# A change to a kernel

A Trainium2 kernel in raw Bass. Each change is traced through the code before it is run; then its result is given, and at the end why.

## The inputs

From the reference program:

~~~python
D_MODEL = 1024
BATCH = 1
SEQ = 256
DEPTH = 1
HEAD_DIM = 64
BLOCK = 128
DIL_PATTERNS = ((128, 1), (512, 4), (2048, 16))
N_DIL_GROUPS = 3
DIL_HEADS_PER_GROUP = 8
DIL_HEADS = N_DIL_GROUPS * DIL_HEADS_PER_GROUP
DIL_WIDTH = DIL_HEADS * HEAD_DIM
DIL_MERGED = DIL_HEADS_PER_GROUP * HEAD_DIM
SWA_WINDOW = 128
SWA_Q_HEADS = 16
SWA_KV_HEADS = 2
SWA_Q_WIDTH = SWA_Q_HEADS * HEAD_DIM
SWA_KV_WIDTH = SWA_KV_HEADS * HEAD_DIM
IN_WIDTHS = (DIL_WIDTH, DIL_WIDTH, DIL_WIDTH, SWA_Q_WIDTH, SWA_KV_WIDTH, SWA_KV_WIDTH, D_MODEL, D_MODEL)
IN_WIDTH = sum(IN_WIDTHS)
MOE_GROUPS = 4
EXPERTS_PER_GROUP = 8
N_EXPERTS = MOE_GROUPS * EXPERTS_PER_GROUP
TOP_K = 2
D_EXPERT = 512
RMS_EPS = 1e-6
DEPTH_2 = 2
N_EVEN = (DEPTH_2 + 1) // 2
N_ODD = DEPTH_2 // 2
POOL_DIM = D_MODEL // 2
POOL_WINDOWS = (2, 4, 8, 16)
N_POOL_GROUPS = len(POOL_WINDOWS)
POOL_GROUP_DIM = POOL_DIM // N_POOL_GROUPS
MLA_HEADS = 8
QK_NOPE_DIM = 64
QK_ROPE_DIM = 32
QK_DIM = QK_NOPE_DIM + QK_ROPE_DIM
def setup_inputs(seed=0):
    out = dict(first_inputs(seed))
    for name, value in second_inputs(seed + 1).items():
        if name != "x":
            out[name + "_2"] = value
    return out
def setup_inputs(seed=0):
    import zlib
    import numpy as np
    out = dict(_drawn_inputs(seed))
    spreads = {}
    factors = {'b_group': 5.099,
     'b_router': 3.162,
     'ev_norm_2': 4.15,
     'ev_pool_scale_2': 4.615,
     'ev_q_norm_2': 8.0,
     'ev_kv_norm_2': 8.0,
     'od_norm_2': 6.097,
     'od_b_rgate_2': 8.0,
     'od_b_igate_2': 8.0,
     'xa_norm_x_2': 8.0,
     'xa_norm_mem_2': 8.0,
     'ffn_norm_2': 3.079,
     'final_norm_2': 2.782}
    for name, (base, spread) in spreads.items():
        noise = np.random.default_rng([zlib.crc32(name.encode()), seed]).standard_normal(out[name].shape)
        drawn = base * np.exp(spread * noise) if base else spread * noise
        out[name] = __import__('jax').numpy.asarray(drawn.astype(out[name].dtype))
    for name, factor in factors.items():
        out[name] = (out[name] * factor).astype(out[name].dtype)
    return out
~~~

## The kernel

This version passes the check below. Parts that the changes do not touch are left out, as marked.

~~~python
from contextlib import ExitStack
from itertools import product
import numpy as np
import concourse.bass as bass
from concourse import mybir
F32 = mybir.dt.float32
F32R = mybir.dt.float32r
I32 = mybir.dt.int32
ALU = mybir.AluOpType
ACT = mybir.ActivationFunctionType
AX = mybir.AxisListType
P = 128
T = 256
D = 1024
DC = D // P
HD = 64
# ... lines 17 to 31 left out
D_FF = 2816
MLA_H, NOPE, ROPE, QK = 8, 64, 32, 96
XA_H, XA_HD = 4, 256
# ... lines 35 to 38 left out
HL = 3
UNIT = 2048
# ... lines 41 to 81 left out
def build(nc, t, out):
    with ExitStack() as ctx:
# ... lines 84 to 92 left out
        whi = [sb(f"whi{i}", [P, UNIT], F32R) for i in range(HL)]
        wlo = [sb(f"wlo{i}", [P, UNIT], F32R) for i in range(HL)]
        xh = sb("xh", [P, DC, T], F32R)
        xl = sb("xl", [P, DC, T], F32R)
        ah = sb("ah", [P, 4, T], F32R)
        al = sb("al", [P, 4, T], F32R)
# ... lines 99 to 106 left out
        ps = ctx.enter_context(nc.psum_tensor("ps", [P, 8, 512], F32))
        pat = c1[:, 0:1024].rearrange("p (g k) -> p g k", g=4)
        ident = c1[:, 1024:1152]
# ... lines 110 to 130 left out
        ks, vs = chunks(44 * T, 1), area(45 * T, 2, P)
# ... lines 132 to 134 left out
        row_no, before = route[:, 0:PAIRS_OUT], route[:, PAIRS_OUT:PAIRS_OUT + P]
# ... lines 136 to 153 left out
        both = area(58 * T + 960, SLOTS)
# ... lines 155 to 189 left out
        hi_ready, lo_ready, unit_used = sem("hi_ready"), sem("lo_ready"), sem("unit_used")
        lin_evac = [sem("lin_evac0"), sem("lin_evac1")]
# ... lines 192 to 198 left out
        h_ready, xh_ready, xl_ready = sem("h_ready"), sem("xh_ready"), sem("xl_ready")
# ... lines 200 to 202 left out
        att_scored, att_biased, att_max, att_exp, att_probs = (sem("att_scored"), sem("att_biased"), sem("att_max"),
                                                               sem("att_exp"), sem("att_probs"))
        third_scored = sem("third_scored")
        att_turned, att_pt, att_mixed, att_out = sem("att_turned"), sem("att_pt"), sem("att_mixed"), sem("att_out")
        def sems(names):
            return [sem(n) for n in names.split()]
# ... lines 209 to 239 left out
        def cut(w, kc, step, n=None):
# ... lines 241 to 271 left out
        u_kv = [[]]
# ... lines 273 to 285 left out
        u_pool = len(units)
        units.append((t["ev_pool_w_2"][0].rearrange("g p n -> p g n"), 4, P))
        memory_weights(7)
        u_evo = cut(t["ev_w_out_2"][0], DC, 256)
# ... lines 290 to 294 left out
            units.append((t[w][0].rearrange("h (k p) n -> p (h k) n", p=P), DC, 256))
        u_kv.append(cut(t["xa_w_kv_2"][1], DC, 256))
        u_odo = cut(t["od_w_out_2"][0], DC, 256)
        u_xa.append(second_attention(1))
        ffn.append(gated_ffn(1))
        trio0 = [0, ffn[0][1]]
        def wview(buf, u, kc, n):
            return buf[u % HL][:, 0:kc * n].rearrange("p (k n) -> p k n", k=kc)
        def usize(u):
            return units[u][1] * units[u][2] if units[u] else UNIT
        def score_bank(step, g):
            if step["kind"] == "dil":
                bank, at = 5 * step["head"], g * T
                if step["nk"] == P:
                    bank, at = step["head"], g * P
# ... lines 310 to 316 stand in the diff
        def gather_bank(c, low):
            return c if low else 4 + c % 4
        compact = nc.dram_tensor("compact_y", (WIDE, D), F32, kind="Internal").ap()
        def attention(kind, l=0):
            steps = []
            if kind == "dil":
                sl = slopes(24)
                for pair, qt, head in product(range(DIL_HEADS // 2), range(2), range(2)):
                        hh, lo = 2 * pair + head, HD * head
                        nk = P * (qt + 1)
                        sc, bi, pv = [], [], []
                        for g in range(3):
                            c = 4 * g + hh // 2
                            sc.append([(qd[lo:lo + HD, c, qt * P:qt * P + P], kd[lo:lo + HD, c, 0:nk])])
                            bi.append((g, float(sl[8 * g + hh]) * 8.0))
                            for kt in range(qt + 1):
                                pv.append((vd[:, kt, (8 * g + hh) * HD:(8 * g + hh + 1) * HD], g, kt))
                        steps.append(dict(nk=nk, qt=qt, scores=sc, bias=bi, merged=True, sink=None, scale=0.125,
                                          kind=kind, head=head, pv=[(lo, 0, pv)], last=hh % 2 == 1 and qt == 1,
                                          y=[qd[:, hh // 2, :]]))
            elif kind == "swa":
                sl = slopes(SWA_HEADS)
                for c in range(8):
                    for qt in range(2):
                        nk = P * (qt + 1)
                        sc, bi, pv = [], [], []
# ... lines 343 to 349 left out
                        steps.append(dict(nk=nk, qt=qt, scores=sc, bias=bi, merged=False, sink=2 * c, scale=0.125,
                                          kind=kind, pv=pv, last=qt == 1, y=[qs[:, c, :]]))
            elif kind == "mla":
                for c in range(4):
                    for qt in range(2):
                        nk = P * (qt + 1)
                        sc, pv = [], []
# ... lines 357 to 360 left out
                        steps.append(dict(nk=nk, qt=qt, scores=sc, bias="causal", merged=False, sink=None,
                                          kind=kind, scale=float(QK) ** -0.5, pv=pv, last=qt == 1, y=[my[:, c, :]]))
            else:
                for h in range(XA_H):
                    for qt in range(2):
                        sc = [[(xq[:, 2 * h + k, qt * P:qt * P + P], xk[:, 2 * h + k, :]) for k in range(2)]]
                        pv = [(0, k, [(xv[:, kt, (2 * h + k) * P:(2 * h + k + 1) * P], 0, kt) for kt in range(2)])
                              for k in range(2)]
                        steps.append(dict(nk=T, qt=qt, scores=sc, bias=None, merged=False, sink=None,
                                          kind=kind, scale=float(XA_HD) ** -0.5, pv=pv, last=qt == 1, by_key=l == 0,
# ... lines 371 to 379 left out
        ypool = chunks(38 * T, 4)
        mk, mv = chunks(8 * T, 8), area(25 * T, 2, 512)
        mq, my = chunks(54 * T, 8), chunks(29 * T, 4)
        xq, xk = chunks(8 * T, 8), chunks(0, 8)
        xv = area(16 * T, 2, 1024)
# ... lines 385 to 388 left out
        S = [scr[:, b * 768:(b + 1) * 768].rearrange("p (g k) -> p g k", g=3) for b in range(3)]
        PT_first = [x[:, 3 * b:3 * b + 3, :].rearrange("p c (b q) -> p (c b) q", q=P) for b in range(2)]
        PT_mla = [area((33 + 2 * b) * T, 4, P) for b in range(2)]
# ... lines 392 to 401 left out
        steps_m = attention("mla")
# ... lines 403 to 405 left out
        def _(sp):
# ... lines 407 to 447 left out
            def store(s, n, i=None):
# ... lines 449 to 451 left out
                sp.sem_inc(store_go, 1)
                if i is not None or s >= 1:
                    sp.wait_ge(y_stored, (0 if i is None else i * (16 * LOOP)) + 16 * s)
                    sp.sem_inc(store_go, 1)
# ... lines 456 to 497 left out
            def ffn_rows(l):
                w = t["ffn_w_down_2"][l]
                pairs = w[0:D_FF - 256].rearrange("(j b k p) n -> b j p k n", p=P, k=2, b=2)
# ... lines 501 to 526 left out
        def _(pe):
# ... lines 528 to 532 left out
            def weights_in(u, i=None, step=6):
                high_in(u, i, step)
                low_in(u, i, step)
            def high_first(o, blocks, u, i=None):
                fresh, st["fresh"] = st["fresh"], False
                high_in(u, i)
                for b, parts in enumerate(blocks):
                    for a, (wh, wl, h, l) in enumerate(parts):
                        if fresh and b == 0 and a % 2 == 0:
                            split_in()
                        nc.tensor.matmul(o[b], wh, h, start=b == 0 and a == 0, stop=False, skip_group_check=True)
                        nc.tensor.matmul(o[b], wh, l, start=False, stop=False, skip_group_check=True)
                low_in(u, i)
                for b, parts in enumerate(blocks):
                    for a, (wh, wl, h, l) in enumerate(parts):
                        mm = nc.tensor.matmul(o[b], wl, h, start=False,
                                              stop=b == len(blocks) - 1 and a == len(parts) - 1,
                                              skip_group_check=True)
                return mm
            def triple(o, parts, first=True, last=True, group=True):
                fresh, st["fresh"] = st["fresh"], False
                mm = None
                for a, (wh, wl, h, l) in enumerate(parts):
# ... lines 556 to 559 left out
                    mm = nc.tensor.matmul(o, wl, h, start=False, stop=last and a == len(parts) - 1,
                                          skip_group_check=not group)
                return mm
            def lin_bank():
                m = st["lin"]
                st["lin"] += 1
                if m >= 2:
                    pe.wait_ge(lin_evac[m % 2], m // 2)
                return ps[:, 6 + m % 2, :].rearrange("p (c t) -> p c t", c=2)
            def feature_unit(u, hsrc=None, lsrc=None, half=None, bank=None):
                hsrc, lsrc = hsrc or xh, lsrc or xl
                _, kc, n = units[u]
# ... lines 572 to 577 left out
                wh, wl = wview(whi, u, kc, n), wview(wlo, u, kc, n)
                if half is None:
                    widths = [min(P, n - at) for at in range(0, n, P)]
                    blocks = [[(wh[:, k, b * P:b * P + w], wl[:, k, b * P:b * P + w], hsrc[:, k, :], lsrc[:, k, :])
# ... lines 582 to 591 left out
            def fourth_unit(u, part):
                _, kc, n = units[u]
# ... lines 594 to 603 left out
            def token_unit(u, part=None, parts=1):
                _, kc, n = units[u]
                if not part:
                    st["bank"] = lin_bank()
                    high_in(u)
                o = st["bank"]
                wh, wl = wview(whi, u, kc, n), wview(wlo, u, kc, n)
                fresh, st["fresh"] = st["fresh"], False
                both = [(tt, k) for tt in range(2) for k in range(kc)]
                steps = [(p, tt, k) for p in range(2) for tt, k in both]
                if part is not None:
                    steps = steps[part * len(steps) // parts:(part + 1) * len(steps) // parts]
                for p, tt, k in steps:
                    h, l = xh[:, k, tt * P:tt * P + P], xl[:, k, tt * P:tt * P + P]
                    if p == 0:
                        if fresh and tt == 0 and k % 2 == 0:
                            split_in()
                        nc.tensor.matmul(o[:, tt, 0:n], h, wh[:, k, :], start=tt == 0 and k == 0, stop=False,
                                         skip_group_check=True)
                        nc.tensor.matmul(o[:, tt, 0:n], l, wh[:, k, :], start=False, stop=False, skip_group_check=True)
                        continue
                    if tt == 0 and k == 0:
                        low_in(u)
                    mm = nc.tensor.matmul(o[:, tt, 0:n], h, wl[:, k, :], start=False, stop=tt == 1 and k == kc - 1,
                                          skip_group_check=True)
                if part is None or part == parts - 1:
                    mm.then_inc(unit_used, 1)
            def squares(k, c, at=0, bank=5, both=False, col=0):
                st["sq"] += 1
                pe.wait_ge(sq_ready, st["sq"])
                for a in range(k, min(k + 2, c) if both else k + 1):
                    mm = nc.tensor.matmul(ps[:, bank, col:col + T], ones[:], hbuf[:, at + a, :], start=a == 0,
                                          stop=k + 2 >= c and (a > k or not both))
                if k + 2 >= c:
                    mm.then_inc(ss_ready, 1)
# ... lines 639 to 642 left out
            def residual(us, bank=5, h=None, l=None):
                for a, u in enumerate(us):
                    feature_unit(u, h, l)
                    if a >= 1:
                        squares(2 * a - 2, DC, bank=bank)
# ... lines 648 to 677 left out
            def split_in():
                st["xl"] += 1
                pe.wait_ge(xl_ready, st["xl"])
            def all_out():
                for b in range(2):
                    pe.wait_ge(lin_evac[b], (st["lin"] + 1 - b) // 2)
# ... lines 684 to 711 left out
                        mm = nc.tensor.matmul(ps[lo:lo + w, 4 + y % 2, k * T + step["qt"] * P:k * T + step["qt"] * P + P],
                                              v, PT[s % 2][:, g * per + kt, :], start=a == 0, stop=a == len(pv) - 1)
# ... lines 714 to 716 left out
            def attend(steps, PT, between=None):
                base = st["step"]
                score(base, steps[0])
                score(base + 1, steps[1])
                for a, step in enumerate(steps):
                    s = base + a
                    if between:
                        between(a)
                    if a + 2 < len(steps):
                        score(s + 2, steps[a + 2])
                    turn(s, step)
                    if a >= 1:
                        mix(s - 1, steps[a - 1], PT)
                mix(base + len(steps) - 1, steps[-1], PT)
                st["step"] += len(steps)
# ... lines 732 to 829 left out
            def experts(p0):
# ... lines 831 to 893 left out
                def down(half, u, m, i=None):
                    add = 0 if i is None else i * LOOP
                    first, last = passes(m)[0], passes(m)[-1]
                    wh, wl = wview(whi, u, 2, D), wview(wlo, u, 2, D)
                    w = P if m < HEAVY else SLOTS
                    def rows_by(src, weights, start=False, stop=False):
                        for s in passes(m):
                            for n in range(2):
                                o, cols = ps[0:w, 4 + 2 * (s - first) + n, :], slice(512 * n, 512 * n + 512)
# ... lines 903 to 964 left out
            wh, wl = wview(whi, 0, DC, 256), wview(wlo, 0, DC, 256)
            for k in range(DC):
# ... lines 967 to 972 left out
                for b in range(2):
                    cols = slice(b * P, b * P + P)
                    nc.tensor.matmul(o[:, b, :], wh[:, k, cols], xh[:, k, :], start=b == 0 and k == 0, stop=False,
                                     skip_group_check=True)
                    nc.tensor.matmul(o[:, b, :], wh[:, k, cols], xl[:, k, :], start=False, stop=False,
                                     skip_group_check=True)
# ... lines 979 to 993 left out
            wh, wl = wview(whi, u, DC, 256), wview(wlo, u, DC, 256)
# ... lines 995 to 1033 left out
            mm.then_inc(h_ready, 1)
# ... lines 1035 to 1089 left out
            wh, wl = wview(whi, u_qup, 2, 768), wview(wlo, u_qup, 2, 768)
# ... lines 1091 to 1111 left out
            wh, wl = wview(whi, u_kvup, 1, 1024), wview(wlo, u_kvup, 1, 1024)
            for h in range(MLA_H):
                mm = triple(ps[0:NOPE, h // 2, (h % 2) * T:(h % 2 + 1) * T],
                            [(wh[:, 0, h * P:h * P + NOPE], wl[:, 0, h * P:h * P + NOPE], ah[:, 2, :], al[:, 2, :])])
            mm.then_inc(mk_mm, 1)
            vh = wh[:, 0, :].rearrange("p (h n) -> p h n", h=MLA_H)[:, :, NOPE:P]
            vl = wl[:, 0, :].rearrange("p (h n) -> p h n", h=MLA_H)[:, :, NOPE:P]
            for tt in range(2):
                o = ps[:, 4 + tt, :].rearrange("p (h n) -> p h n", h=MLA_H)
                h, l = ah[:, 2, tt * P:tt * P + P], al[:, 2, tt * P:tt * P + P]
                nc.tensor.matmul(o, h, vh, start=True, stop=False)
                nc.tensor.matmul(o, l, vh, start=False, stop=False)
                mm = nc.tensor.matmul(o, h, vl, start=False, stop=True)
            mm.then_inc(unit_used, 1)
            memory_unit(0, 6)
            split_in()
            weights_in(u_pool)
            wh, wl = wview(whi, u_pool, 4, P), wview(wlo, u_pool, 4, P)
            for half in range(2):
                o = lin_bank()
                for b in range(2):
                    g = 2 * half + b
                    mm = triple(o[:, b, :], [(wh[:, g, :], wl[:, g, :], ah[:, g, :], al[:, g, :])])
            mm.then_inc(unit_used, 1)
            pe.wait_ge(mq_turned, 1)
# ... lines 1137 to 1148 stand in the diff
                def out_of(m):
                    pe.wait_ge(lin_evac[m % 2], m // 2 + 1)
                def scores(h):
                    if h >= 1:
                        pe.wait_ge(att_biased, base + 2 * h)
                    for step in steps_x[l][2 * h:2 * h + 2]:
                        for a, (q, k) in enumerate(step["scores"][0]):
                            mm = nc.tensor.matmul(score_bank(step, 0), q, k, start=a == 0, stop=a == 1)
                    mm.then_inc(att_scored, 2)
                def turns(h):
                    pe.wait_ge(att_pt, base + 2 * h)
                    for qt in range(2):
                        s = base + 2 * h + qt
                        pe.wait_ge(att_probs, s + 1)
                        for kt in range(2):
                            mm = nc.tensor.transpose(ps[:, 2 + qt, kt * P:kt * P + P],
                                                     S[s % 3][:, 0, kt * P:kt * P + P], ident)
                        mm.then_inc(att_turned, 1)
                def mixes(h):
                    pe.wait_ge(att_pt, base + 2 * h + 2)
# ... lines 1169 to 1176 left out
                    mm.then_inc(att_mixed, 2)
                def both_some(o, ks):
                    for n, u in enumerate(uo[0:2]):
# ... lines 1180 to 1183 left out
                        wh, wl = wview(whi, u, DC, 256), wview(wlo, u, DC, 256)
                        for b in range(2):
                            for k in ks:
                                cols = slice(b * P, b * P + P)
                                nc.tensor.matmul(o[n][:, b, :], wh[:, k, cols], xh[:, k, :], start=b == 0 and k == 0,
                                                 stop=False, skip_group_check=True)
                                nc.tensor.matmul(o[n][:, b, :], wh[:, k, cols], xl[:, k, :], start=False, stop=False,
                                                 skip_group_check=True)
# ... lines 1192 to 1230 left out
            for a in range(2):
                u = u_rg + a
                weights_in(u)
                wh, wl = wview(whi, u, DC, 256), wview(wlo, u, DC, 256)
# ... lines 1235 to 1256 left out
        def _(act):
            st = dict(hi=0, lin=0, step=0, split=0, want=0, norm=0, sums=0, top=moe)
            def hi(u, i=None, step=6):
# ... lines 1260 to 1264 left out
                nc.scalar.activation(whi[u % HL][:, 0:n], raw[u % RAW][:, 0:n], ACT.Copy).then_inc(hi_ready, 1)
            def ahead(u):
                while st["hi"] < min(u + HL, st["top"]):
                    hi(st["hi"])
                    st["hi"] += 1
            def split_high(src, dst, used=None):
                st["split"] += 1
                st["want"] += 1
                act.wait_ge(h_ready, st["want"])
                if used is not None:
                    act.wait_ge(unit_used, used)
                nc.scalar.activation(dst, src, ACT.Copy).then_inc(xh_ready, 1)
# ... lines 1277 to 1282 left out
            def high_pair(a, gain, high):
                for c in (2 * a, 2 * a + 1):
                    last = nc.scalar.activation(high[:, c, :], x[:, c, :], ACT.Copy, scale=vcol(gain, c))
                last.then_inc(xh_ready, 1)
            def residual(us, gain, high):
                for a, u in enumerate(us):
                    ahead(u)
                    m = st["lin"]
                    act.wait_ge(lin_evac[m % 2], m // 2 + 1)
                    high_pair(a, gain, high)
                    st["lin"] += 1
# ... lines 1294 to 1314 left out
            def evac(u, m, dst, func=ACT.Copy):
                act.wait_ge(unit_used, u + 1)
                nc.scalar.activation(dst, ps[:, 6 + m % 2, :].rearrange("p (c t) -> p c t", c=2),
                                     func).then_inc(lin_evac[m % 2], 1)
            def stage(us, tokens=None):
                for a, u in enumerate(us):
                    ahead(u)
                    m = st["lin"]
                    if tokens and m % 2 == 0:
# ... lines 1324 to 1328 left out
                        last.then_inc(lin_evac[0], 1)
                    st["lin"] += 1
            def exps(s, step):
                act.wait_ge(att_max, s + 1)
                b, nk = s % 3, step["nk"]
                n = len(step["scores"])
                if step["sink"] is not None:
                    for g in range(2):
                        nc.scalar.activation(sm[:, b, 12 + g:13 + g],
                                             sink_row[:, step["sink"] + g:step["sink"] + g + 1],
                                             ACT.Exp, bias=sm[:, b, 3 + g:4 + g])
                if step["merged"]:
                    last = nc.scalar.activation(S[b][:, 0:n, 0:nk], S[b][:, 0:n, 0:nk], ACT.Exp,
                                                bias=sm[:, b, 3:4], scale=step["scale"], accum_out=sm[:, b, 6:7])
                else:
                    for g in range(n):
                        last = nc.scalar.activation(S[b][:, g, 0:nk], S[b][:, g, 0:nk], ACT.Exp,
                                                    bias=sm[:, b, 3 + g:4 + g], scale=step["scale"],
                                                    accum_out=sm[:, b, 6 + g:7 + g])
                last.then_inc(att_exp, 1)
            def copy_turned(s, step, PT):
                act.wait_ge(att_turned, s + 1)
# ... lines 1351 to 1357 stand in the diff
                    last = nc.scalar.activation(PT[s % 2][:, 4:n, :],
                                                ps[:, 3, 0:(n - 4) * P].rearrange("p (b q) -> p b q", q=P), ACT.Copy)
                last.then_inc(att_pt, 1)
            def attend(steps, PT, between=None):
                base = st["step"]
                exps(base, steps[0])
                for a, step in enumerate(steps):
                    if a + 1 < len(steps):
                        exps(base + a + 1, steps[a + 1])
                    copy_turned(base + a, step, PT)
                    if between:
                        between(a)
                st["step"] += len(steps)
            def attend_two(PT, between):
                n = len(steps_a)
                exps(0, steps_a[0])
                exps(1, steps_a[1])
                for s in range(0, n, 2):
                    copy_turned(s, steps_a[s], PT)
                    copy_turned(s + 1, steps_a[s + 1], PT)
# ... lines 1378 to 1383 left out
            def experts(p0):
                def gathered(c):
                    act.wait_ge(gath_mm, c + 1 if c < 4 else c + 5)
                    nc.scalar.activation(xc_h[:, c, 0:PAIRS_OUT], ps[:, gather_bank(c, False), :], ACT.Copy).then_inc(gath_h, 1)
# ... lines 1388 to 1390 left out
                def window(s, m, row):
                    w = P if m < HEAVY else SLOTS
                    nc.scalar.activation(got_h[s % 2][:, :, 0:w], xc_h[:, :, bass.ds(row, w)],
                                         ACT.Copy).then_inc(win_h, 1)
# ... lines 1395 to 1400 left out
                def up_out(u, s, i=None):
                    act.wait_ge(unit_used, (0 if i is None else i * (6 * LOOP)) + u)
                    nc.scalar.activation(hid[s % 2], ps[:, 2 + s % 2, :], ACT.Copy).then_inc(pair_out, 1)
# ... lines 1404 to 1406 left out
                def y_there(u, m, i=None):
                    act.wait_ge(unit_used, (0 if i is None else i * (6 * LOOP)) + u)
                    first, w = passes(m)[0], P if m < HEAVY else SLOTS
                    for s in passes(m):
# ... lines 1411 to 1413 left out
                        nc.scalar.activation(y_out[s % 2][0:w, :], ps[0:w, at:at + 2, :].rearrange("p b n -> p (b n)"),
                                             ACT.Copy).then_inc(r_y, 1)
                def hidden_high(m, i=None):
                    add, first = 0 if i is None else i * LOOP, passes(m)[0]
                    if m >= HEAVY:
                        act.wait_ge(r_hid, add + first + 1)
                        nc.scalar.activation(hid_h[first % 2][:, :, 0:SLOTS],
                                             hid[first % 2][:, 0:256].rearrange("p (k s) -> p k s", k=4),
                                             ACT.Copy).then_inc(r_hid_h, 1)
                        return
                    for s in passes(m):
                        act.wait_ge(r_hid_mm, add + s + 1)
                        nc.scalar.activation(hid_h[s % 2], ps[:, 6 + s - first, :].rearrange("p (k s) -> p k s", k=4),
                                             ACT.Copy).then_inc(r_hid_h, 1)
# ... lines 1428 to 1503 left out
                for a in range(4):
                    for c in (2 * a, 2 * a + 1):
                        last = nc.scalar.activation(xh[:, c, :], mem[:, c, :], ACT.Copy, scale=vcol("xa_m0", c))
                    last.then_inc(xh_ready, 1)
# ... lines 1508 to 1513 left out
            def y_scale(tt):
                act.wait_ge(y_landed[2 * tt], 16)
                first = y_back[:, 2 * tt, :]
                nc.scalar.activation(first, first, ACT.Copy, scale=gates[:, tt, 0:1]).then_inc(y_scaled, 1)
            def gated(p0, n, trio):
# ... lines 1519 to 1521 left out
                def high(j, ready, used=None, i=None):
# ... lines 1523 to 1525 left out
                    nc.scalar.activation(ah[:, 2 * (j % 2):2 * (j % 2) + 2, :],
                                         hid[j % 2].rearrange("p (c t) -> p c t", c=2), ACT.Copy).then_inc(ah_ready, 1)
# ... lines 1528 to 1562 left out
            for q in range(4):
                act.wait_ge(first_landed[q], 16)
                nc.scalar.activation(whi[0][:, 512 * q:512 * q + 512], raw[0][:, 512 * q:512 * q + 512],
                                     ACT.Copy).then_inc(first_hi if q < 3 else hi_ready, 1)
# ... lines 1567 to 1606 left out
            act.wait_ge(h_ready, st["want"] + 1)
# ... lines 1608 to 1613 left out
            last.then_inc(xh_ready, 1)
            experts(moe)
            def memory_out(l, a):
                u = u_kv[l][a]
                ahead(u)
                evac(u, st["lin"], xk[:, 2 * a:2 * a + 2, :] if a < 4 else xv[:, :, (a - 4) * 256:(a - 3) * 256])
                st["lin"] += 1
# ... lines 1621 to 1632 left out
            for b in range(4):
# ... lines 1634 to 1637 left out
                last.then_inc(xh_ready, 1)
# ... lines 1639 to 1653 left out
            act.wait_ge(h_ready, st["want"])
            for c in range(2):
                last = nc.scalar.activation(ah[:, c, :], lat[:, c, :], ACT.Copy, scale=vcol("q_norm", c))
            last.then_inc(xh_ready, 1)
# ... lines 1658 to 1674 left out
            nc.scalar.activation(mq[0:QK, :, :], ps[0:QK, 0:4, :].rearrange("p b (c t) -> p (b c) t", c=2),
                                 ACT.Copy).then_inc(mq_there, 1)
            memory_out(0, 5)
            ahead(u_kvup)
            act.wait_ge(mk_mm, 1)
            nc.scalar.activation(mk[0:NOPE, :, :], ps[0:NOPE, 0:4, :].rearrange("p b (c t) -> p (b c) t", c=2),
                                 ACT.Copy).then_inc(mk_there, 1)
            split_high(ypool, ah[:], u_kvup + 1)
            memory_out(0, 6)
            ahead(u_pool)
            act.wait_ge(unit_used, u_pool + 1)
            for half in range(2):
                m = st["lin"] + half
                for b in range(2):
                    last = nc.scalar.activation(ypool[:, 2 * half + b, :],
                                                ps[:, 6 + m % 2, b * T:b * T + T], ACT.Identity,
# ... lines 1691 to 1703 stand in the diff
                base = st["step"]
                def exps_of(h):
                    for a in (2 * h, 2 * h + 1):
                        exps(base + a, steps_x[l][a])
                def copies_of(h):
                    for a in (2 * h, 2 * h + 1):
                        copy_turned(base + a, steps_x[l][a], PT_later)
                def out_high(h):
                    act.wait_ge(att_mixed, base + 2 * h + 2)
                    nc.scalar.activation(xh[:, 2 * h:2 * h + 2, :], ps[:, 4 + h % 2, :].rearrange("p (c t) -> p c t", c=2),
                                         ACT.Copy).then_inc(xh_ready, 1)
                    st["split"] += 1
                ahead(uq[0])
                root()
# ... lines 1718 to 1748 left out
            for a in range(4):
                ahead(u_od[4 + a] if a < 3 else u_rg)
                m = st["lin"]
                act.wait_ge(lin_evac[m % 2], m // 2 + 1)
# ... lines 1753 to 1798 left out
        def _(dve):
# ... lines 1800 to 1805 left out
            def lo(u, i=None, step=6):
# ... lines 1807 to 1810 left out
                v.tensor_tensor(wlo[u % HL][:, 0:n], raw[u % RAW][:, 0:n], whi[u % HL][:, 0:n].bitcast(F32),
                                ALU.subtract).then_inc(lo_ready, 1)
            def ahead(u):
                while st["lo"] < min(u + HL, st["top"]):
                    lo(st["lo"])
                    st["lo"] += 1
            def split_low(src, high, low, used=None):
                st["split"] += 1
                dve.wait_ge(xh_ready, st["split"])
                if used is not None:
                    dve.wait_ge(unit_used, used)
                v.tensor_tensor(low, src, high.bitcast(F32), ALU.subtract).then_inc(xl_ready, 1)
            def low_pair(a, gain, high, low):
                st["split"] += 1
                dve.wait_ge(xh_ready, st["split"])
# ... lines 1826 to 1828 left out
                last.then_inc(xl_ready, 1)
# ... lines 1830 to 1838 left out
            def norm(src, c, width, gain, dst=None, squared=False, done=None, at=0, bank=5, between=None,
# ... lines 1840 to 1846 left out
                to = hbuf if dst is None else dst
                high, low = parts or (xh, xl)
                for k in range(at, at + c, 2):
                    last = scaled(to, src, k, min(k + 2, at + c), gain, rstd[:], k - at)
                    if dst is None:
                        last.then_inc(h_ready, 1)
# ... lines 1853 to 1859 left out
            def root(width, to, bank=5, col=0):
# ... lines 1861 to 1863 left out
                v.reciprocal(to, to).then_inc(ms_ready, 1)
# ... lines 1865 to 1896 left out
            def all_out():
                for b in range(2):
                    dve.wait_ge(lin_evac[b], (st["lin"] + 1 - b) // 2)
# ... lines 1900 to 1909 left out
            def residual(us, gain):
                for a, u in enumerate(us):
                    ahead(u)
                    m = st["lin"]
                    dve.wait_ge(unit_used, u + 1)
                    v.tensor_tensor(x[:, 2 * a:2 * a + 2, :], bank(m), x[:, 2 * a:2 * a + 2, :],
                                    ALU.add).then_inc(lin_evac[m % 2], 1)
                    dve.wait_ge(lin_evac[m % 2], m // 2 + 1)
                    square(x, 2 * a, 2 * a + 2)
                    low_pair(a, gain, xb_h, xb_l)
                    st["lin"] += 1
                all_out()
# ... lines 1922 to 1926 left out
            def bias_max(s, step):
# ... lines 1928 to 1930 left out
                b, nk, n = s % 3, step["nk"], len(step["scores"])
# ... lines 1932 to 1959 left out
            def probs(s, step):
                dve.wait_ge(att_exp, s + 1)
                b, nk, n = s % 3, step["nk"], len(step["scores"])
                k = 1 if step["merged"] else n
                if step["sink"] is not None:
                    link(v.tensor_tensor(sm[:, b, 6:6 + k], sm[:, b, 6:6 + k], sm[:, b, 12:12 + k], ALU.add))
                link(v.reciprocal(sm[:, b, 9:9 + k], sm[:, b, 6:6 + k]))
                if step["merged"]:
                    last = v.tensor_scalar(S[b][:, 0:n, 0:nk], S[b][:, 0:n, 0:nk], sm[:, b, 9:10], None, ALU.mult)
                else:
                    for g in range(n):
                        if step.get("by_key"):
                            last = v.scalar_tensor_tensor(out=S[b][:, g, 0:nk], in0=S[b][:, g, 0:nk],
                                                          scalar=sm[:, b, 9 + g:10 + g], in1=mem_rstd,
                                                          op0=ALU.mult, op1=ALU.mult)
                        else:
                            last = v.tensor_scalar(S[b][:, g, 0:nk], S[b][:, g, 0:nk], sm[:, b, 9 + g:10 + g], None,
                                                   ALU.mult)
                last.then_inc(att_probs, 1)
            def attend(steps, y_of, between=None):
                base = st["step"]
                def out(a):
                    step = steps[a]
                    if step["last"]:
                        dve.wait_ge(att_mixed, base + a + 1)
                        w = len(step["y"])
                        v.tensor_copy(y_of(st["yk"], w), ps[:, 4 + st["y"] % 2, 0:w * T].rearrange("p (c t) -> p c t",
                                                                                    c=w)).then_inc(att_out, 1)
                        st["y"] += 1
                        st["yk"] += w
                st["yk"] = 0
                bias_max(base, steps[0])
                bias_max(base + 1, steps[1])
                for a, step in enumerate(steps):
                    probs(base + a, step)
                    if a >= 2:
                        out(a - 2)
                    if a + 2 < len(steps):
                        bias_max(base + a + 2, steps[a + 2])
                    if between:
                        between(a)
                out(len(steps) - 2)
                out(len(steps) - 1)
                dve.wait_ge(att_out, st["y"])
                st["step"] += len(steps)
# ... lines 2005 to 2234 left out
            for q in range(4):
# ... lines 2236 to 2239 left out
                cols = slice(512 * q, 512 * q + 512)
# ... lines 2241 to 2343 left out
            v.tensor_tensor(col(23), col(22), col(20), ALU.subtract).then_inc(route_two, 1)
# ... lines 2345 to 2373 left out
            v.tensor_tensor(both, ident[:, 0:SLOTS], ident[:, SLOTS:], ALU.add).then_inc(both_set, 1)
# ... lines 2375 to 2382 left out
            dve.wait_ge(xh_ready, st["split"])
# ... lines 2384 to 2388 left out
            last.then_inc(xl_ready, 1)
# ... lines 2390 to 2398 left out
            def fold(to, done):
                link(v.tensor_tensor(to[:, 0:4, :], to[:, 0:4, :], to[:, 4:8, :], ALU.add))
                link(v.tensor_tensor(to[:, 0:2, :], to[:, 0:2, :], to[:, 2:4, :], ALU.add))
                v.tensor_tensor(to[:, 0, :], to[:, 0, :], to[:, 1, :], ALU.add).then_inc(done, 1)
# ... lines 2403 to 2411 left out
            def ev_low(b):
                st["split"] += 1
                dve.wait_ge(xh_ready, st["split"])
# ... lines 2415 to 2417 left out
                last.then_inc(xl_ready, 1)
# ... lines 2419 to 2442 left out
            v.tensor_tensor(lat[:, 0:2, :], ev_bank(0), rstd_two, ALU.mult).then_inc(h_ready, 1)
# ... lines 2444 to 2449 left out
            dve.wait_ge(xh_ready, st["split"])
# ... lines 2451 to 2453 left out
            last.then_inc(xl_ready, 1)
# ... lines 2455 to 2467 left out
            dve.sem_inc(pool_in, 1)
# ... lines 2469 to 2472 left out
            dve.sem_inc(kr_there, 1)
            v.scalar_tensor_tensor(out=kv_scaled[:, 0, :], in0=lat[:, 2, :], scalar=vcol("kv_norm", 0), in1=kv_rstd,
                                   op0=ALU.mult, op1=ALU.mult).then_inc(h_ready, 1)
# ... lines 2476 to 2492 left out
                            ALU.mult).then_inc(mq_read, 1)
            dve.wait_ge(mq_read, 1)
            ahead(u_kv[0][5])
            v.tensor_tensor(mq[0:QK, :, :], mq[0:QK, :, :], hbuf[0:QK, :, :], ALU.add).then_inc(mq_turned, 1)
            dve.wait_ge(first_root, 1)
            scaled(x, x, 0, DC, "g_final", first_rstd)
            dve.wait_ge(pooled_there, 1)
            dve.sem_inc(h_ready, 1)
            dve.wait_ge(unit_used, u_kvup + 1)
            v.tensor_copy(mv, ps[:, 4:6, :]).then_inc(kv_out, 1)
            ahead(u_kvup)
            split_low(ypool, ah[:], al[:], u_kvup + 1)
            ahead(u_kv[0][6])
            st["lin"] += 3
# ... lines 2507 to 2524 stand in the diff
                base = st["step"]
                def biased_of(h):
                    for a in (2 * h, 2 * h + 1):
                        bias_max(base + a, steps_x[l][a])
                def probs_of(h):
                    for a in (2 * h, 2 * h + 1):
                        probs(base + a, steps_x[l][a])
                def query_out(h):
                    scaled_out(uq[h], xq[:, 2 * h:2 * h + 2, :])
                def out_low(h):
                    st["split"] += 1
                    dve.wait_ge(xh_ready, st["split"])
                    two = slice(2 * h, 2 * h + 2)
                    v.tensor_tensor(xl[:, two, :], ps[:, 4 + h % 2, :].rearrange("p (c t) -> p c t", c=2),
                                    xh[:, two, :].bitcast(F32), ALU.subtract).then_inc(xl_ready, 1)
# ... lines 2540 to 2568 left out
            for a in range(4):
# ... lines 2570 to 2572 left out
                v.tensor_tensor(lxb[:, 2 * a:2 * a + 2, 4:], bank(m), rstd_two, ALU.mult).then_inc(lin_evac[m % 2], 1)
                st["lin"] += 1
                dve.wait_ge(lin_evac[m % 2], m // 2 + 1)
# ... lines 2576 to 2585 left out
                dve.sem_inc(h_ready, 1)
# ... lines 2587 to 2596 left out
            dve.sem_inc(h_ready, 4)
# ... lines 2598 to 2619 left out
            dve.sem_inc(h_ready, 4)
# ... lines 2621 to 2629 left out
        def _(pool):
            pool.wait_ge(att_mixed, len(steps_a))
# ... lines 2632 to 2672 left out
            pool.sem_inc(angles, 1)
# ... lines 2674 to 2684 left out
            pool.sem_inc(pooled_there, 1)
# ... lines 2686 to 2699 left out
def kernel(**inputs):
# ... lines 2701 to 2711 left out
    cols = {"g_mix": a["g_mix"], "g_ffn": a["g_ffn"], "g_final": a["g_final"], "ev_norm": a["ev_norm_2"],
# ... lines 2713 to 2727 left out
~~~

## The check

Each version is built for the chip and then run in the instruction-level simulator with its race detector on. The run must end, and the outputs must be finite and agree with the reference within bounds. A version can fail by a data race, a semaphore race, a deadlock, NaN or inf, wrong values, a read of memory that it has not written, or a refusal by the build. The simulator fills memory that was never written with NaN and refuses most reads of bytes that still belong to an earlier tile.

## Change 1, to the kernel above

~~~diff
--- before.py
+++ after.py
@@ -310,7 +310,7 @@
                 elif g == 2:
                     bank, at = 1, step["head"] * T
             else:
-                bank, at = g, step["qt"] * T if step["kind"] == "swa" else 0
+                bank, at = g, step["qt"] * T if step["kind"] != "xa" else 0
                 if step["kind"] == "xa":
                     bank = step["qt"]
             return ps[:, bank, at:at + step["nk"]]
@@ -1137,12 +1137,96 @@
             pe.wait_ge(mk_there, 1)
             pe.wait_ge(mk_rope_there, 1)
             pe.wait_ge(kv_out, 1)
-            def memory_between(a):
-                if a < 4:
-                    token_unit(u_kv[0][7], a, 4)
-            attend(steps_m, PT_mla, memory_between)
-            st["fresh"] = True
-            residual(u_evo)
+            base, splits = st["step"], st["xl"]
+            pairs = len(steps_m) // 2
+            def scores_m(c):
+                pe.wait_ge(att_biased, base + 2 * c)
+                for step in steps_m[2 * c:2 * c + 2]:
+                    for g, ((q, k),) in enumerate(step["scores"]):
+                        mm = nc.tensor.matmul(score_bank(step, g), q, k, start=True, stop=True)
+                    mm.then_inc(att_scored, 1)
+            def turns_m(c):
+                pe.wait_ge(att_pt, base + 2 * c)
+                for qt in range(2):
+                    n = base + 2 * c + qt
+                    pe.wait_ge(att_probs, n + 1)
+                    for g in range(2):
+                        for kt in range(qt + 1):
+                            at = (g * (qt + 1) + kt) * P
+                            mm = nc.tensor.transpose(ps[:, 2 + qt, at:at + P], S[n % 3][:, g, kt * P:kt * P + P], ident)
+                    mm.then_inc(att_turned, 1)
+            def mixes_m(c):
+                pe.wait_ge(att_pt, base + 2 * c + 2)
+                if c >= 2:
+                    pe.wait_ge(xl_ready, splits + c)
+                for qt, step in enumerate(steps_m[2 * c:2 * c + 2]):
+                    for at, _, pv in step["pv"]:
+                        for a, (val, g, kt) in enumerate(pv):
+                            mm = nc.tensor.matmul(ps[at:at + HD, 4 + c % 2, qt * P:qt * P + P], val,
+                                                  PT_mla[qt][:, g * (qt + 1) + kt, :], start=a == 0, stop=a == qt)
+                mm.then_inc(att_mixed, 2)
+            def evo_in(k):
+                return (xh[:, k, :], xl[:, k, :]) if k < 4 else (ah[:, k - 4, :], al[:, k - 4, :])
+            def evo_some(n, ks):
+                u = u_evo[n]
+                if ks[0] == 0:
+                    weights_in(u)
+                wh, wl = wview(whi, u, DC, 256), wview(wlo, u, DC, 256)
+                for b in range(2):
+                    for k in ks:
+                        cols, (h, low) = slice(b * P, b * P + P), evo_in(k)
+                        nc.tensor.matmul(o[n][:, b, :], wh[:, k, cols], h, start=b == 0 and k == 0, stop=False,
+                                         skip_group_check=True)
+                        nc.tensor.matmul(o[n][:, b, :], wh[:, k, cols], low, start=False, stop=False,
+                                         skip_group_check=True)
+                        mm = nc.tensor.matmul(o[n][:, b, :], wl[:, k, cols], h, start=False, stop=b == 1 and k == 7,
+                                              skip_group_check=True)
+                if ks[-1] == 7:
+                    mm.then_inc(unit_used, 1)
+            def evo_unit(u):
+                wh, wl = wview(whi, u, DC, 256), wview(wlo, u, DC, 256)
+                to = lin_bank()
+                blocks = [[(wh[:, k, b * P:b * P + P], wl[:, k, b * P:b * P + P], *evo_in(k)) for k in range(DC)]
+                          for b in range(2)]
+                high_first([to[:, b, :] for b in range(2)], blocks, u).then_inc(unit_used, 1)
+            scores_m(0)
+            token_unit(u_kv[0][7], 0, 4)
+            token_unit(u_kv[0][7], 1, 4)
+            scores_m(1)
+            token_unit(u_kv[0][7], 2, 4)
+            turns_m(0)
+            token_unit(u_kv[0][7], 3, 4)
+            mixes_m(0)
+            scores_m(2)
+            turns_m(1)
+            o = [lin_bank(), lin_bank()]
+            split_in()
+            evo_some(0, (0, 1))
+            mixes_m(1)
+            scores_m(3)
+            turns_m(2)
+            evo_some(0, (2, 3))
+            mixes_m(2)
+            turns_m(3)
+            evo_some(1, (0, 1, 2, 3))
+            split_in()
+            evo_some(0, (4,))
+            mixes_m(3)
+            split_in()
+            evo_some(0, (5,))
+            evo_some(1, (4, 5))
+            split_in()
+            evo_some(0, (6,))
+            evo_some(1, (6,))
+            split_in()
+            evo_some(0, (7,))
+            evo_some(1, (7,))
+            st["step"] += len(steps_m)
+            squares(0, DC)
+            evo_unit(u_evo[2])
+            squares(2, DC)
+            evo_unit(u_evo[3])
+            squares(4, DC)
             def cross(l):
                 uq, uo = u_xa[l]
                 base, first = st["step"], st["lin"]
@@ -1351,7 +1435,7 @@
                 if s >= 2:
                     act.wait_ge(att_mixed, s - 1)
                 n = len(step["scores"]) * step["nk"] // P
-                bank = 2 + step["qt"] if step["kind"] == "xa" else 2
+                bank = 2 + step["qt"] if step["kind"] in ("xa", "mla") else 2
                 last = nc.scalar.activation(PT[s % 2][:, 0:min(n, 4), :],
                                             ps[:, bank, 0:min(n, 4) * P].rearrange("p (b q) -> p b q", q=P), ACT.Copy)
                 if n > 4:
@@ -1691,13 +1775,37 @@
                                                 scale=vcol("pool_scale", 2 * half + b))
                 last.then_inc(lin_evac[m % 2], 1)
             st["lin"] += 2
-            def memory_last(a):
-                if a == 4:
-                    memory_out(0, 7)
-            attend(steps_m, PT_mla, memory_last)
-            for src, at in ((ypool, 0), (my, 4)):
-                for k in (0, 2):
-                    split_high(src[:, k:k + 2, :], xh[:, at + k:at + k + 2, :], u_kv[0][-1] + 1)
+            base, pool_last = st["step"], st["lin"] - 1
+            def exps_m(c):
+                for a in (2 * c, 2 * c + 1):
+                    exps(base + a, steps_m[a])
+            def copies_m(c):
+                for a in (2 * c, 2 * c + 1):
+                    copy_turned(base + a, steps_m[a], PT_mla)
+            def high_m(c):
+                st["split"] += 1
+                act.wait_ge(att_mixed, base + 2 * c + 2)
+                nc.scalar.activation(ah[:, c, :], ps[:, 4 + c % 2, 0:T], ACT.Copy).then_inc(xh_ready, 1)
+            exps_m(0)
+            ahead(u_kv[0][7])
+            copies_m(0)
+            exps_m(1)
+            evac(u_kv[0][7], st["lin"], xv[:, :, 768:1024])
+            st["lin"] += 1
+            for m in (pool_last - 1, pool_last):
+                act.wait_ge(lin_evac[m % 2], m // 2 + 1)
+            nc.scalar.activation(xh[:, 0:4, :], ypool, ACT.Copy).then_inc(xh_ready, 1)
+            st["split"] += 1
+            copies_m(1)
+            high_m(0)
+            exps_m(2)
+            copies_m(2)
+            high_m(1)
+            exps_m(3)
+            copies_m(3)
+            high_m(2)
+            high_m(3)
+            st["step"] += len(steps_m)
             residual(u_evo, "xa_x0", xb_h)
             def cross(l):
                 uq, uo = u_xa[l]
@@ -2507,18 +2615,34 @@
             def memory_ahead(l, a):
                 ahead(u_kv[l][a])
                 st["lin"] += 1
-            def memory_last(a):
-                if a == 1:
-                    ahead(u_pool)
-                if a == 5:
-                    memory_ahead(0, 7)
-            attend(steps_m, lambda k, w: my[:, k:k + w, :], memory_last)
-            all_out()
-            dve.sem_inc(h_ready, 4)
-            for src, at in ((ypool, 0), (my, 4)):
-                for k in (0, 2):
-                    to = slice(at + k, at + k + 2)
-                    split_low(src[:, k:k + 2, :], xh[:, to, :], xl[:, to, :], u_kv[0][-1] + 1)
+            base = st["step"]
+            def biased_m(c):
+                for a in (2 * c, 2 * c + 1):
+                    bias_max(base + a, steps_m[a])
+            def probs_m(c):
+                for a in (2 * c, 2 * c + 1):
+                    probs(base + a, steps_m[a])
+            def low_m(c):
+                st["split"] += 1
+                dve.wait_ge(xh_ready, st["split"])
+                v.tensor_tensor(al[:, c, :], ps[:, 4 + c % 2, 0:T], ah[:, c, :].bitcast(F32),
+                                ALU.subtract).then_inc(xl_ready, 1)
+            biased_m(0)
+            probs_m(0)
+            ahead(u_pool)
+            biased_m(1)
+            probs_m(1)
+            biased_m(2)
+            split_low(ypool, xh[:, 0:4, :], xl[:, 0:4, :])
+            probs_m(2)
+            low_m(0)
+            memory_ahead(0, 7)
+            biased_m(3)
+            low_m(1)
+            probs_m(3)
+            low_m(2)
+            low_m(3)
+            st["step"] += len(steps_m)
             residual(u_evo, "xa_x0")
             def cross(l):
                 uq, uo = u_xa[l]
~~~

### Trace

1. Hunks in order.
   - `score_bank`: mla gets columns `qt * T` in bank g (0 or 1).
   - PE: `attend` and `residual(u_evo)` are replaced by scores_m/turns_m/mixes_m/evo_some/evo_unit. Banks are 0-1 scores, 2-3 transposes, 4-5 mixes, 6-7 linear. Semaphores are att_*, xl_ready and unit_used.
   - ACT `copy_turned`: the mla bank is 2+qt.
   - ACT block: exps_m, copies_m, high_m into `ah[:, c, :]`; ypool goes into `xh[:, 0:4]`.
   - DVE block: biased_m, probs_m, low_m into `al[:, c, :]`; `all_out` and `sem_inc(h_ready, 4)` go away.

2. Shapes. qt=0 has nk 128 at column 0; qt=1 has nk 256 at 256..511, inside one 512-word bank. Transposes for qt=1 use `at = (g*2+kt)*P`, up to 512, in bank 3. `copy_turned` takes n = 2*256/128 = 4 blocks from bank 2+qt, so `n > 4` never fires. The dil list has 24 steps and swa 16, both even, so `PT[s % 2]` equals `PT_mla[qt]` provided nothing odd comes between.

3. Split counts. ACT raises xh_ready once for ypool and four times in high_m: 5. DVE takes 5 (split_low, four low_m) and raises xl_ready 5 times. PE calls `split_in()` before evo_some(0,(0,1)), (4,), (5,), (6,), (7,): 5. The removed four `h_ready` increments match the four `split_high` calls that advanced `want`; both are gone. No wait is left short.

4. First trip. PE scores_m(0) gives att_scored base+2. DVE biases steps 0 and 1; ACT exps_m(0); DVE probs_m(0). PE token parts 0 and 1, then scores_m(1) on att_biased base+2. turns_m(0) needs att_probs base+2. DVE biased_m(1) for step base+3 reuses the S slot of step base, freed by turns_m(0), which needs nothing later. ACT copies_m(0), then mixes_m(0) on att_pt base+2. Part 2 of the token unit needs the low half of `u_kv[0][7]`; `ahead(u_kv[0][6])` has already produced units up to two ahead, which includes it.

5. Middle trip. PE scores_m(2) waits att_biased base+4, given by biased_m(1). DVE biased_m(2) needs the slot of step base+2, turned by turns_m(1), whose probs came from probs_m(1). ACT: exps_m(1), evac of `u_kv[0][7]` (all token parts are before mixes_m(0)), xh copy, copies_m(1), whose att_mixed waits base+1 and base+2 are met by mixes_m(0). DVE split_low then probs_m(2) needs exps_m(2), after high_m(0): reachable. PE scores_m(3) waits att_biased base+6, met by biased_m(2).

6. Last trip. DVE biased_m(3) needs step base+4 turned: turns_m(2) waits probs_m(2), earlier on DVE. exps_m(3), low_m(1) and probs_m(3) follow; copies_m(3) needs att_mixed base+6 at most, from mixes_m(2), which waits xl_ready splits+2, i.e. low_m(0). mixes_m(3) waits splits+3, low_m(1). No cycle appears. The exact S-slot wait at lines 1928-1930 is left out.

7. Does mixes_m(2) overwrite bank 4 while it is being read? high_m(0) reads it, then low_m(0) waits xh_ready and reads it, then raises xl_ready to splits+2. `pe.wait_ge(xl_ready, splits + c)` covers both readers; c=3 does the same for bank 5. squares(0) later writes bank 5 after the fifth split_in, hence after low_m(3).

8. Are ah and al still in use when high_m(0) writes? ACT passed `unit_used >= u_pool + 1`, and PE consumed al after its xl_ready, so the DVE subtraction that read ah is finished too. xh still holds the memory operand until the token unit ends; evac waits `unit_used` for it before the ypool copy. ypool itself is covered by the two lin_evac waits, and DVE inherits that order through xh_ready.

9. Weights. `ahead(u_kv[0][7])` on ACT yields high halves through u_evo[1]. DVE `ahead(u_pool)` gives low u_evo[0], `memory_ahead(0, 7)` low u_evo[1], before PE's evo_some(1,...) must finish. Unit 2 needs the slot of `u_kv[0][7]`, long used. lin_bank for the two evo banks waits on the last pool bank and `u_kv[0][7]`, both evacuated by ACT. Bank m+2 waits on DVE's residual of u_evo[0], which needs its unit_used.

10. Accumulation. evo_some sets start only at b=0, k=0; the Trainium skill on PSUM says that clears the bank's bits in the written quadrants, so b=1's first write overwrites and the rest add. Each of k=0..7 is visited once for both n, with three products. Rows 0-3 are ypool and 4-7 the mla output, the old order. In mixes_m each start clears bits only over finished columns; the two heads lie in different quadrants.

11. Squares: 0 after units 0 and 1, 2 after unit 2, 4 after unit 3, matching the printed residual loop. Whether a tail in lines 648 onward did more (k=6, or setting fresh) is not printed.

12. Bank sharing: scores_m raises att_scored after the qt=0 step and goes on writing columns 256..511 of banks 0 and 1, while DVE may read columns 0..127 there. The bytes are disjoint. On hardware the skill's PSUM page calls the same bank and quadrant a collision. Does the check see it? The unchanged swa layout splits qt=0 and qt=1 over the same banks by `qt * T`, and dil puts two heads' third group in bank 1; such layouts only pay if neighbouring steps are in flight together. The waits in `score` are not printed, so this stays open.

13. Weighing. Counts, reuse and order close on the printed lines. The riskiest new access is mixes_m(2) over bank 4, closed by the `xl_ready` wait. What remains is the shared score bank and the unseen residual tail. The forecast is a pass, with a data race as the main alternative.

Verdict before the run: it passes the check (chance of passing: 73 in 100).

### Result

The version failed with a data race.

~~~text
PsumBankConflict: PSUM bank conflict (core 0): DVE READ(ps) and the earlier PE WRITE(ps) both use PSUM bank 0, partitions 0-31, and nothing orders them: the earlier instruction is PE instruction #5422 and engine DVE is only synchronized with PE instructions through #5421.
Prior Instruction I-6427 :  PE Matmult out=[dt.float32@ps_set+256:[[4096, 128], [1, 256]]] in=[dt.float32@arena_set+2048:[[15872, 96], [1, 256]], dt.float32@arena_set+13952:[[15872, 96], [1, 128]]] start_tensor_calc=True stop_tensor_calc=True tile_size=(128, 128) tile_position=(0, 0) 
Current Instruction I-14244 : DVE TensorTensor wait:S[att_turned]>=30 out=[dt.float32@scr_set+1536:[[2304, 128], [1, 128]]] in=[dt.float32@ps_set:[[4096, 128], [1, 128]], dt.float32@arena_set+11648:[[15872, 128], [1, 128]]] op=AluOpType.add 
~~~

## Trying a fix

Step 12 found it: PE #5422 is the `qt=1` matmul (256 columns at `ps_set+256`), the DVE read is `qt=0`'s bank 0, and `mm.then_inc(att_scored, 1)` releases that read one matmul early. Both steps' scores must precede any count, as in `scores(h)`.

~~~diff
--- before.py
+++ after.py
@@ -1145,5 +1145,5 @@
                     for g, ((q, k),) in enumerate(step["scores"]):
                         mm = nc.tensor.matmul(score_bank(step, g), q, k, start=True, stop=True)
-                    mm.then_inc(att_scored, 1)
+                mm.then_inc(att_scored, 2)
             def turns_m(c):
                 pe.wait_ge(att_pt, base + 2 * c)
~~~

The count still grows by two per pair, but only after the pair's last score, so no DVE read meets a later write of that pair; `att_biased` holds back the next pair. `scores_m` waits on nothing that the delayed reads must supply within its own pair, so no deadlock arises. Transposes use separate banks and each mix pair raises one joint count. The unseen `residual` tail, perhaps a last `squares`, remains the main risk. Chance of passing: 85 in 100.

The patched version passed the check.

The run confirms that one count after both steps closes the reported conflict; the patched version was not run on a chip. The patch cures the fault. It gives up the overlap in which DVE biases `qt=0` while PE scores `qt=1`. That "`att_biased` holds back the next pair" rests partly on left-out lines, since its increment is not printed. The feared missing `squares` did not show in the run. The try's "must precede any count" is stricter than the rule: a bank for each `qt`, or a PE wait for the `qt=0` reads before the `qt=1` scores, would also keep that read and write apart.

## Why change 1 failed

The rule, in the check's message and on the Trainium skill's PSUM page, is that accesses by two engines that nothing orders conflict by bank and quadrant, whatever the columns. Before the change mla was issued through `score`, whose waits are not printed; that version passed the check. On a chip (not run), the page says overlapping accesses raise `PSUM_COLLISION` and spoil the read, so harm is real where they coincide.

The trace in hindsight. Step 12 found the exact pair, then asked "Does the check see it?" and left it open. The printed text of the check does not name PSUM bank conflicts; the result shows that its race detector reports one as a data race. The step leaned on swa and dil, assuming their layouts implied permission to overlap; the code that issues them is not printed, and the printed `attend` uses `score`, a different routine from the fully printed `scores_m`. The printed cross-attention `scores` was the better comparison: it uses a bank per qt and raises `att_scored` by 2 only after both steps. The failing `scores_m` has neither; the patched version takes over the single raise.

Step 13's "Counts, reuse and order close" was therefore false as to order. Step 4 took "att_scored base+2" as one event, without asking what PE issues after the first of its two increments.

Step 2's "24 steps" for dil is wrong: `8 * g + hh` with `slopes(24)` gives eight heads, so 4 × 2 × 2 = 16. The parity conclusion survives.

To carry over. When a change writes two PSUM tiles under one wait but raises a semaphore after each, check which bank and quadrants the second write uses while another engine may read the first. Disjoint columns of one bank and quadrant do not separate two engines.
